# A change to a kernel

A Trainium2 kernel in raw Bass. Each change is traced through the code before it is run; then its result is given, and at the end why.

## The inputs

From the reference program:

~~~python
D_MODEL = 1024
BATCH = 1
SEQ = 256
DEPTH = 1
CHUNK = 64
ATTN_HEADS = 8
ATTN_KV_HEADS = 2
HEAD_DIM = 64
ATTN_WIDTH = ATTN_HEADS * HEAD_DIM
KV_WIDTH = ATTN_KV_HEADS * HEAD_DIM
ATTN_SCALE = HEAD_DIM ** -0.5
IDX_HEADS = 4
IDX_DIM = 64
IDX_ROPE_DIM = 32
IDX_SCALE = (IDX_HEADS ** -0.5) * (IDX_DIM ** -0.5)
IDX_TOPK_MAX = 256
QUERY_BLOCK = 128
POOL_GROUPS = 4
POOL_WINDOWS = (2, 4, 8, 16)
POOL_WIDTH = 512
POOL_GROUP_DIM = POOL_WIDTH // POOL_GROUPS
N_EXPERTS = 32
TOP_K = 4
EXPERT_DIM = D_MODEL
SWIGLU_ALPHA = 1.702
SWIGLU_LIMIT = 7.0
EXPERT_BLOCK = 256
ROPE_THETA = 10000.0
NORM_EPS = 1e-6
IN_SPLITS = (ATTN_WIDTH, KV_WIDTH, KV_WIDTH, IDX_HEADS * IDX_DIM, IDX_DIM, IDX_HEADS, POOL_WIDTH, D_MODEL, D_MODEL)
IN_WIDTH = ATTN_WIDTH + 2 * KV_WIDTH + IDX_HEADS * IDX_DIM + IDX_DIM + IDX_HEADS + POOL_WIDTH + 2 * D_MODEL
kernel_name = "hybrid_dsa_pool_moe_block"
_drawn_inputs = setup_inputs
def setup_inputs(seed: int = 0) -> dict:
    key = jax.random.key(seed)
    ks = jax.random.split(key, 24)
    L = DEPTH
    def normal(k, shape, scale):
        return jax.random.normal(k, shape, jnp.float32) * scale
    x = normal(ks[0], (BATCH, SEQ, D_MODEL), 1.0)
    offsets = jax.random.randint(ks[1], (BATCH, 1), 0, 16, dtype=jnp.int32) * CHUNK
    positions = jnp.arange(SEQ, dtype=jnp.int32)[None, :] + offsets
    return {
        "x": x,
        "positions": positions,
        "norm1_g": 1.0 + normal(ks[2], (L, D_MODEL), 0.05),
        "w_in": normal(ks[3], (L, D_MODEL, IN_WIDTH), D_MODEL ** -0.5),
        "q_norm_g": 1.0 + normal(ks[4], (L, HEAD_DIM), 0.05),
        "k_norm_g": 1.0 + normal(ks[5], (L, HEAD_DIM), 0.05),
        "idx_k_norm_g": 1.0 + normal(ks[6], (L, IDX_DIM), 0.05),
        "idx_k_norm_b": normal(ks[7], (L, IDX_DIM), 0.05),
        "w_branch_attn": normal(ks[8], (L, ATTN_WIDTH, D_MODEL), ATTN_WIDTH ** -0.5),
        "pool_mix_w": normal(ks[9], (L, POOL_GROUPS, POOL_GROUP_DIM, POOL_GROUP_DIM), POOL_GROUP_DIM ** -0.5),
        "pool_scale": 1.0 + normal(ks[10], (L, POOL_WIDTH), 0.05),
        "w_branch_pool": normal(ks[11], (L, POOL_WIDTH, D_MODEL), POOL_WIDTH ** -0.5),
        "w_out": normal(ks[12], (L, D_MODEL, D_MODEL), D_MODEL ** -0.5),
        "norm2_g": 1.0 + normal(ks[13], (L, D_MODEL), 0.05),
        "router_w": normal(ks[14], (L, D_MODEL, N_EXPERTS), D_MODEL ** -0.5),
        "router_b": normal(ks[15], (L, N_EXPERTS), 0.01),
        "w_gate_up": normal(ks[16], (L, N_EXPERTS, D_MODEL, 2 * EXPERT_DIM), D_MODEL ** -0.5),
        "b_gate_up": normal(ks[17], (L, N_EXPERTS, 2 * EXPERT_DIM), 0.02),
        "w_down": normal(ks[18], (L, N_EXPERTS, EXPERT_DIM, D_MODEL), EXPERT_DIM ** -0.5),
        "b_down": normal(ks[19], (L, N_EXPERTS, D_MODEL), 0.02),
    }
def setup_inputs(seed=0):
    import zlib
    import numpy as np
    out = dict(_drawn_inputs(seed))
    spreads = {}
    factors = {'q_norm_g': 2.762, 'b_gate_up': 5.549, 'b_down': 6.459}
    for name, (base, spread) in spreads.items():
        noise = np.random.default_rng([zlib.crc32(name.encode()), seed]).standard_normal(out[name].shape)
        drawn = base * np.exp(spread * noise) if base else spread * noise
        out[name] = __import__('jax').numpy.asarray(drawn.astype(out[name].dtype))
    for name, factor in factors.items():
        out[name] = (out[name] * factor).astype(out[name].dtype)
    return out
~~~

## The kernel

This version passes the check below. Parts that the changes do not touch are left out, as marked.

~~~python
import concourse.bass as bass
from concourse import mybir
from contextlib import ExitStack
P = 128
SEQ = 256
D = 1024
NB = SEQ // P
KC = D // P
HEADS, KV, HD = 8, 2, 64
IH, ID, IROPE = 4, 64, 32
CHUNK = 64
N_SEL = 64
GROUPS, PW = 4, 512
WINDOWS = (2, 4, 8, 16)
E, TOPK = 32, 4
T = 64
PAIRS = E // 2
BANK = 512
C_Q, C_K, C_QI, C_KI, C_POOL, C_GA, C_GP = 0, 512, 768, 1024, 1092, 1604, 2628
IN_W = 3652
EPS = 1e-6
SCALE = HD ** -0.5
IDX_SCALE = (IH ** -0.5) * (ID ** -0.5)
ALPHA, LIMIT = 1.702, 7.0
K_IDENT, K_TRI, K_ONES, K_IOTA, K_INVF = 0, 128, 256, 384, 448
K_W = 480
R_QG, R_KG, R_IG, R_IB, R_RB = 0, 64, 128, 192, 256
R_W = 288
P_G1, P_PS, P_G2 = 0, 8, 12
P_W = 20
SLOTS = 12
PRE_UNITS = 24
PAIR_UNITS = 24
UW = 2048
NEG_MASK = -3.0e38
REPL = -3.4e38
PAD = -3.39e38
BIG_RANK = 1.0e6
TWO_PI = 6.283185307179586
MAGIC = 12582912.0
def two_pi_parts():
    import numpy as np
    c1 = 6.28125
    c2 = float(np.float32(np.floor((TWO_PI - c1) * 2.0 ** 21) / 2.0 ** 21))
    c3 = float(np.float32(TWO_PI - c1 - c2))
    return c1, c2, c3
def block_kernel(nc, x_d, pos_d, w_in, w_a, w_b, w_out, mix_d, router_d, w_gu, w_dn, b_dn,
                 consts_d, bands_d, rows_d, cols_d, bgu_d, out_d):
    f32, i32 = mybir.dt.float32, mybir.dt.int32
    ALU = mybir.AluOpType
    ACT = mybir.ActivationFunctionType
    AX = mybir.AxisListType.X
    ctx = ExitStack()
    with ctx:
        def sb(name, width, dt=f32, parts=P):
            return ctx.enter_context(nc.sbuf_tensor(name, [parts, width], dt))
        def sem(name):
            return ctx.enter_context(nc.semaphore(name))
        def v3(ap, a):
            return ap.rearrange("p (a n) -> p a n", a=a)
        def v4(ap, a, b):
            return ap.rearrange("p (a b n) -> p a b n", a=a, b=b)
        ring = [sb(f"ring{s}", UW) for s in range(SLOTS)]
        consts = sb("consts", K_W)
        rows = sb("rows", R_W)
        cols = sb("cols", P_W)
        bgu_t = sb("bgu", E * KC * 2)
        small = sb("small", 256)
        x_t = sb("x", NB * D)
        xn_t = sb("xn", NB * D)
        hT_t = sb("hT", KC * SEQ)
# ... lines 72 to 82 left out
        rt_t = sb("rt", 2 * NB * SEQ)
        attnT_t = sb("attnT", 4 * SEQ)
        big = sb("big", 6144)
# ... lines 86 to 98 left out
        hT = v3(hT_t[:, :], KC)
# ... lines 100 to 112 left out
        PT = [big[:, 1024:2048].rearrange("p (k h q) -> p k h q", k=1, h=HEADS),
# ... lines 114 to 121 left out
        gu_sb = big[:, 2048:3072]
# ... lines 123 to 132 left out
        rw = v3(pool_t[:, 0:KC * E], KC)
        bank = [ctx.enter_context(nc.psum_tensor(f"bank{j}", [P, BANK], f32)) for j in range(8)]
        PAIR_BANKS = [(0, 1), (2, 3), (4, 5)]
        TB = [bank[6], bank[7]]
        unit_in = [sem(f"unit_in{s}") for s in range(SLOTS)]
        unit_used = [sem(f"unit_used{s}") for s in range(SLOTS)]
        x_in = [sem("x_in0"), sem("x_in1")]
        ident_in, cols_in, small_in, late_in = sem("ident_in"), sem("cols_in"), sem("small_in"), sem("late_in")
        rw_in, bd_in = sem("rw_in"), sem("bd_in")
        act_step, dve_step = sem("act_step"), sem("dve_step")
        xn_ready = sem("xn_ready")
        t_ready = sem("t_ready")
        t_read = [sem("t_read0"), sem("t_read1")]
        job_ready, job_read = sem("job_ready"), sem("job_read")
        gate_out = sem("gate_out")
        ms_ready, root_ready = sem("ms_ready"), sem("root_ready")
        trig_arg, trig_ready = sem("trig_arg"), sem("trig_ready")
        roped = sem("roped")
        relu_ready, relu_used = sem("relu_ready"), sem("relu_used")
        mixedT_ready = sem("mixedT_ready")
        att_masked, att_exp, prob_ready = sem("att_masked"), sem("att_exp"), sem("prob_ready")
        merged_ready, x2_ready, h2_ready = sem("merged_ready"), sem("x2_ready"), sem("h2_ready")
        lg_ready, ex_ready, gates_ready = sem("lg_ready"), sem("ex_ready"), sem("gates_ready")
        n_ready = sem("n_ready")
        out_done = sem("out_done")
        sel_ready, selg_ready, rank_down = sem("sel_ready"), sem("selg_ready"), sem("rank_down")
        gu_done = [sem("guA_done"), sem("guB_done")]
        gu_copied = [sem("guA_copied"), sem("guB_copied")]
        biased, clipped = sem("biased"), sem("clipped")
        sig_ready, act_ready = sem("sig_ready"), sem("act_ready")
        up_ready, prod_ready = sem("up_ready"), sem("prod_ready")
        down_done = sem("down_done")
        d_copied = [sem("d_copied0"), sem("d_copied1")]
        JOBS = ["TA0", "TA1", "S0", "S1", "G0", "G1", "TB0", "TB1", "X0", "X1", "Y0", "Y1", "Y2", "Y3"]
        done = {j: sem(f"{j}_done") for j in JOBS}
        read = {j: sem(f"{j}_read") for j in JOBS}
        groups = [(C_K, 512), (C_KI, 68), (C_Q, 512), (C_POOL, 512),
                  (C_GA, 512), (C_GA + 512, 512), (C_GP, 512), (C_GP + 512, 512)]
        def pre_unit_src(u):
            if u < 16:
                c0, n = groups[u // 2]
                k0 = 4 * (u % 2)
                return w_in[k0 * P:(k0 + 4) * P, c0:c0 + n].rearrange("(k p) n -> p k n", p=P), n * 4
            w, r0 = [(w_a, 16), (w_b, 18), (w_out, 20)][0 if u < 18 else 1 if u < 20 else 2]
            r = (u - r0) * 2 * P
            return w[r:r + 2 * P, :].rearrange("(k p) n -> p k n", p=P), 2 * D
        def pair_unit_src(p, u):
            if u < 16:
                row = (2 * p + u // 8) * D + (u % 8) * P
                return w_gu[bass.ds(row, P), :]
            j = u - 16
            row = (2 * p + j % 2) * D + (j // 2) * 2 * P
            return w_dn[bass.ds(row, 2 * P), :].rearrange("(k p) n -> p k n", p=P)
        (TJ_X, TJ_K, TJ_QI, TJ_KI, TJ_L0, TJ_L1, TJ_Q, TJ_MIX, TJ_POOL, TJ_S0, TJ_S1,
         TJ_P0, TJ_P1, TJ_O, TJ_M, TJ_H2, TJ_R, TJ_RANK, TJ_G) = (
            0, 4, 5, 6, 7, 9, 11, 25, 29, 13, 15, 19, 21, 27, 31, 35, 39, 40, 41)
        BJ_WA, BJ_WB, BJ_WO, BJ_BD = 8, 10, 12, 14
        def short_read(eng, n):
            eng.wait_ge(t_read[0], (n + 1) // 2)
            eng.wait_ge(t_read[1], n // 2)
        block = ctx.enter_context(nc.Block())
        @block.sync
        def _(sp):
            for b in range(NB):
                sp.dma_start(x[:, b, :], x_d[b * P:(b + 1) * P, :]).then_inc(x_in[b], 16)
            def pre_unit(u):
                s = u % SLOTS
                if u >= SLOTS:
                    sp.wait_ge(unit_used[s], u // SLOTS)
                src, w = pre_unit_src(u)
                k = 4 if u < 16 else 2
                sp.dma_start(v3(ring[s][:, 0:w], k), src).then_inc(unit_in[s], 16)
            def pair_unit(p, u, uses):
                s = u % SLOTS
                sp.wait_ge(unit_used[s], uses)
                dst = ring[s][:, :] if u < 16 else v3(ring[s][:, :], 2)
                sp.dma_start(dst, pair_unit_src(p, u)).then_inc(unit_in[s], 16)
            for u in range(PRE_UNITS):
                pre_unit(u)
            for u in range(SLOTS):
                pair_unit(0, u, PRE_UNITS // SLOTS)
            sp.wait_ge(n_ready, 1)
            n = sp.value_load(n_t[0:1, 0:1], min_val=PAIRS, max_val=4 * PAIRS)
            with sp.Fori(0, n - 1) as it:
                here = sp.snap(it % PAIRS)
                after = sp.snap((it + 1) % PAIRS)
                uses1 = sp.snap(2 * it + 3)
                uses2 = sp.snap(2 * it + 4)
                for u in range(SLOTS, PAIR_UNITS):
                    pair_unit(here, u, uses1)
                for u in range(SLOTS):
                    pair_unit(after, u, uses2)
            last_uses = sp.snap(2 * n + 1)
            for u in range(SLOTS, PAIR_UNITS):
                pair_unit(PAIRS - 1, u, last_uses)
            credit = sp.snap(n + 1)
            for j in range(4):
                b, h = j // 2, j % 2
                sp.wait_ge(read[f"Y{j}"], credit)
                sp.dma_start(out_d[b * P:(b + 1) * P, 512 * h:512 * h + 512], x[:, b, 512 * h:512 * h + 512]).then_inc(out_done, 16)
            sp.wait_ge(out_done, 64)
        @block.gpsimd
        def _(pool_e):
            pool_e.dma_start(consts[:, P:K_W], consts_d[:, P:K_W]).then_inc(small_in, 16)
            pool_e.dma_start(rows[:, :], rows_d.to_broadcast([P, R_W])).then_inc(small_in, 16)
            pool_e.dma_start(posi[:, :], pos_d).then_inc(small_in, 16)
            pool_e.dma_start(bands_t, bands_d).then_inc(late_in, 16)
            pool_e.dma_start(mixw, mix_d.rearrange("g c d -> c g d")).then_inc(late_in, 16)
            pool_e.dma_start(bgu_t[:, :], bgu_d).then_inc(late_in, 16)
            pool_e.wait_ge(t_ready, TJ_Q + 2)
            pool_e.dma_start(q_t[0:E, :], b_dn).then_inc(bd_in, 16)
            pool_e.wait_ge(t_ready, TJ_MIX + 2)
            pool_e.dma_start(rw, router_d.rearrange("(k p) e -> p k e", p=P)).then_inc(rw_in, 16)
        @block.scalar
        def _(act):
            steps = [0]
            def step(ins):
                steps[0] += 1
                ins.then_inc(act_step, 1)
                act.wait_ge(act_step, steps[0])
            def evac(dst, src, s):
                return nc.scalar.activation(dst, src, ACT.Copy).then_inc(s, 1)
            def root(col, n, which):
                act.wait_ge(ms_ready, which)
                nc.scalar.activation(small[:, col:col + n], small[:, col:col + n], ACT.Sqrt).then_inc(root_ready, 1)
            for j in JOBS:
                if j.startswith("Y"):
                    act.sem_inc(read[j], 1)
            for s in (*gu_copied, *d_copied, act_ready):
                act.sem_inc(s, 1)
            act.dma_start(ident, consts_d[:, 0:P]).then_inc(ident_in, 16)
            act.dma_start(cols[:, :], cols_d).then_inc(cols_in, 16)
            for b in range(NB):
                act.wait_ge(x_in[b], 16)
                nc.scalar.activation(xn[:, b, :], x[:, b, :], ACT.Square, accum_out=small[:, 128 + b:129 + b]).then_inc(xn_ready, 1)
# ... lines 268 to 272 left out
            def job(j, dst):
                for b in range(NB):
                    act.wait_ge(job_ready, 2 * j + b + 1)
                    n = groups[j][1]
                    src = bank[PAIR_BANKS[j % 3][b]][:, 0:n]
                    nc.scalar.activation(dst[:, b, :], src, ACT.Copy, scale=small[:, 128 + b:129 + b]).then_inc(job_read, 1)
            def gate_job(j, dst, half):
                for b in range(NB):
                    act.wait_ge(job_ready, 2 * j + b + 1)
                    src = bank[PAIR_BANKS[j % 3][b]][:, :]
                    nc.scalar.activation(dst[:, b, half * 512:half * 512 + 512], src, ACT.Sigmoid,
                                         scale=small[:, 128 + b:129 + b]).then_inc(job_read, 1)
            def tcopy(j, dst, n=BANK, func=ACT.Copy):
                act.wait_ge(t_ready, j + 1)
                src = TB[j % 2][:, 0:n]
                if len(dst.shape) == 3:
                    src = v3(src, dst.shape[1])
                if len(dst.shape) == 4:
                    src = v4(src, dst.shape[1], dst.shape[2])
                nc.scalar.activation(dst, src, func).then_inc(t_read[j % 2], 1)
# ... lines 293 to 333 left out
            for b in range(NB):
                nc.scalar.activation(xn[:, b, :], x[:, b, :], ACT.Copy, scale=small[:, 128 + b:129 + b]).then_inc(xn_ready, 1)
            act.wait_ge(lg_ready, 1)
            for b in range(NB):
                nc.scalar.activation(rt_t[:, 128 + 32 * b:160 + 32 * b], rt_t[:, 40 * b:40 * b + E], ACT.Exp,
                                     bias=small[:, 190 + b:191 + b]).then_inc(ex_ready, 1)
            act.wait_ge(t_ready, TJ_G + 1)
            nc.scalar.activation(rt_t[0:E, 256:256 + SEQ], TB[TJ_G % 2][0:E, 0:SEQ], ACT.Copy).then_inc(t_read[TJ_G % 2], 1)
            def take(j, dst, src, count):
                act.wait_ge(done[j], count)
                nc.scalar.activation(dst, src, ACT.Copy).then_inc(read[j], 1)
            def take_gather(count):
                for h in range(2):
                    take(f"G{h}", xg[:, h * 512:h * 512 + 512], TB[h][:, :], count)
            take_gather(1)
            act.wait_ge(n_ready, 1)
            n = act.value_load(n_t[0:1, 0:1], min_val=PAIRS, max_val=4 * PAIRS)
            with act.Fori(0, n) as it:
                c1 = act.snap(it + 1)
                c2 = act.snap(it + 2)
                c21 = act.snap(2 * it + 1)
                c22 = act.snap(2 * it + 2)
                def copy_gu(e, done_count):
                    act.wait_ge(gu_done[e], done_count)
                    for h in range(2):
                        ins = nc.scalar.activation(gu_sb[:, h * 512:h * 512 + 512], bank[2 * e + h][:, :], ACT.Copy)
                    ins.then_inc(gu_copied[e], 1)
                def sigmoid(count):
                    act.wait_ge(clipped, count)
                    nc.scalar.activation(sg, gu1[:, :, 0, :], ACT.Sigmoid, scale=ALPHA).then_inc(sig_ready, 1)
                copy_gu(0, c1)
                for h in range(2):
                    take(f"S{h}", selgT[:, h * P:h * P + P], TB[h][:, 0:P], c1)
                sigmoid(c21)
                copy_gu(1, c1)
                take_gather(c2)
                sigmoid(c22)
                act.wait_ge(down_done, c1)
                nc.scalar.activation(dsb[:, 0:512], bank[4][:, :], ACT.Copy).then_inc(d_copied[0], 1)
        @block.vector
        def _(dve):
            steps = [0]
            def step(ins):
                steps[0] += 1
                ins.then_inc(dve_step, 1)
                dve.wait_ge(dve_step, steps[0])
            V = nc.vector
            rdy = [0]
            def root_and_reciprocal(col, n, scale, which):
                V.tensor_scalar(small[:, col:col + n], small[:, col:col + n], scale, EPS, ALU.mult, ALU.add).then_inc(ms_ready, 1)
                dve.wait_ge(root_ready, 2 * which - 1)
                V.reciprocal(small[:, col:col + n], small[:, col:col + n]).then_inc(root_ready, 1)
                dve.wait_ge(root_ready, 2 * which)
            def gained(j, c0, b, gain):
                dve.wait_ge(t_ready, j + 1)
                g = cols[:, gain + c0:gain + c0 + 4].unsqueeze(2).to_broadcast([P, 4, P])
                V.tensor_tensor(hT[:, c0:c0 + 4, b * P:b * P + P], v3(TB[j % 2][:, :], 4), g, ALU.mult).then_inc(t_read[j % 2], 1)
            dve.wait_ge(cols_in, 16)
            for j in range(4):
                gained(TJ_X + j, 4 * (j % 2), j // 2, P_G1)
            dve.wait_ge(xn_ready, NB)
            root_and_reciprocal(128, 2, 1.0 / D, 1)
            dve.wait_ge(small_in, 48)
            posf = small[:, 188:190]
# ... lines 398 to 406 left out
            step(V.scalar_tensor_tensor(out=angs[4], in0=angs[0], scalar=-1.0, in1=angs[0], op0=ALU.mult, op1=ALU.max))
            V.tensor_scalar(angs[3], angs[4], -1.0, TWO_PI / 4, ALU.mult, ALU.add).then_inc(trig_arg, 1)
            cos = v3(cos_t, NB)
            sin = v3(sin_t, NB)
            def rope(src, outs, nh, half, stride):
                cb = cos[:, :, ::stride].unsqueeze(2).to_broadcast([P, NB, nh, half])
                sb_ = sin[:, :, ::stride].unsqueeze(2).to_broadcast([P, NB, nh, half])
# ... lines 414 to 423 left out
            def head_squares(src, nh, col):
                sq = big[:, 1024:1024 + NB * nh * HD].rearrange("p (b h n) -> p b h n", b=NB, h=nh)
                step(V.tensor_tensor(sq, src, src, ALU.mult))
                step(V.tensor_reduce(out=small[:, col:col + NB * nh], in_=big[:, 1024:1024 + NB * nh * HD].rearrange("p (a n) -> p a n", n=HD),
                                     op=ALU.add, axis=AX))
            def scaled(src, nh, col, gain):
                r = small[:, col:col + NB * nh].rearrange("p (b h) -> p b h", b=NB).unsqueeze(3).to_broadcast([P, NB, nh, HD])
                g = gain.unsqueeze(1).unsqueeze(1).to_broadcast([P, NB, nh, HD])
                step(V.tensor_tensor(src, src, r, ALU.mult))
                step(V.tensor_tensor(src, src, g, ALU.mult))
# ... lines 434 to 509 left out
            def tcopy(j, dst):
                dve.wait_ge(t_ready, j + 1)
                V.tensor_copy(dst, v3(TB[j % 2][:, :], 4)).then_inc(t_read[j % 2], 1)
# ... lines 513 to 521 left out
            def gated(j0, b, gate):
                j = j0 + b
                for h in range(2):
                    dve.wait_ge(job_ready, 2 * j + 1 + h)
                    V.tensor_tensor(gate[:, b, 512 * h:512 * h + 512], bank[PAIR_BANKS[j % 3][h]][:, :],
                                    gate[:, b, 512 * h:512 * h + 512], ALU.mult).then_inc(job_read, 1)
            for b in range(NB):
                gated(BJ_WA, b, siga)
            for b in range(NB):
                gated(BJ_WB, b, sigp)
                dve.wait_ge(job_read, 2 * (BJ_WB + b) + 2)
                V.tensor_tensor(siga[:, b, :], siga[:, b, :], sigp[:, b, :], ALU.add).then_inc(merged_ready, 1)
            for j in (1, 3):
                tcopy(TJ_M + j, hT[:, 4:8, (j // 2) * P:(j // 2) * P + P])
            for b in range(NB):
                j = BJ_WO + b
                for h in range(2):
                    dve.wait_ge(job_ready, 2 * j + 1 + h)
                    V.tensor_tensor(x[:, b, 512 * h:512 * h + 512], bank[PAIR_BANKS[j % 3][h]][:, :],
                                    x[:, b, 512 * h:512 * h + 512], ALU.add).then_inc(job_read, 1)
                dve.wait_ge(job_read, 2 * j + 2)
                dve.sem_inc(x2_ready, 1)
                if b == 0:
                    for g in range(2):
                        gained(TJ_H2 + g, 4 * g, 0, P_G2)
            for g in range(2):
                gained(TJ_H2 + 2 + g, 4 * g, 1, P_G2)
            dve.wait_ge(xn_ready, 2 * NB)
            root_and_reciprocal(128, 2, 1.0 / D, 4)
            lgp = v3(rt_t[:, 0:80], NB)
            rex = v3(rt_t[:, 128:192], NB)
            rwork = v3(rt_t[:, 192:256 + 16], NB)
            rwork = v3(rt_t[:, 512:592], NB)
            msk = v3(rt_t[:, 640:704], NB)
            gex = v3(rt_t[:, 704:768], NB)
            step(V.memset(lgp[:, :, E:E + 8], PAD))
            dve.wait_ge(t_ready, TJ_R + 1)
            lgs = v3(TB[TJ_R % 2][:, 0:SEQ], NB)[:, :, 0:E]
            for b in range(NB):
                ins = V.scalar_tensor_tensor(out=lgp[:, b, 0:E], in0=lgs[:, b, :], scalar=small[:, 128 + b:129 + b],
                                             in1=rows[:, R_RB:R_RB + E], op0=ALU.mult, op1=ALU.add)
            ins.then_inc(t_read[TJ_R % 2], 1)
            dve.wait_ge(t_read[TJ_R % 2], TJ_R // 2 + 1)
            tops = small[:, 204:220]
            for b in range(NB):
                step(V.max(out=tops[:, 8 * b:8 * b + 8], in_=lgp[:, b, 0:E]))
                step(V.memset(tops[:, 8 * b + TOPK:8 * b + 8], PAD))
            V.tensor_scalar(small[:, 190:192], v3(tops, NB)[:, :, 0], -1.0, None, ALU.mult).then_inc(lg_ready, 1)
            for b in range(NB):
                step(V.match_replace(out=rwork[:, b, :], in_to_replace=tops[:, 8 * b:8 * b + 8], in_values=lgp[:, b, :], imm_value=REPL))
            step(V.tensor_scalar(msk, rwork[:, :, 0:E], -3.395e38, None, ALU.is_lt))
            dve.wait_ge(ex_ready, 2)
# ... lines 574 to 578 left out
            step(V.tensor_scalar(notm, msk, -BIG_RANK, BIG_RANK, ALU.mult, ALU.add))
            dve.wait_ge(t_ready, TJ_RANK + 1)
            ranks = v3(TB[TJ_RANK % 2][:, 0:SEQ], NB)[:, :, 0:E]
            step(V.tensor_tensor(rank, ranks, notm, ALU.add))
# ... lines 583 to 585 left out
            for r in (2, 3):
                step(V.scalar_tensor_tensor(out=small[:, 223:224], in0=cnt, scalar=float(r * T), in1=small[:, 223:224], op0=ALU.is_gt, op1=ALU.add))
            V.tensor_scalar(n_t[:, :], small[:, 223:224], float(PAIRS), float(PAIRS), ALU.mult, ALU.add).then_inc(n_ready, 1)
            dve.wait_ge(n_ready, 1)
            dve.sem_inc(t_read[TJ_RANK % 2], 1)
            iota4 = iota.unsqueeze(1).unsqueeze(1).to_broadcast([P, NB, 2, T])
            def make_sel(p):
                r = rank[:, :, bass.ds(2 * p, 2)].unsqueeze(3).to_broadcast([P, NB, 2, T])
                V.tensor_tensor(sel, iota4, r, ALU.is_equal).then_inc(sel_ready, 1)
            def take_xgT(count):
                for h in range(2):
                    dve.wait_ge(done[f"X{h}"], count)
                    g = cols[:, P_G2 + 4 * h:P_G2 + 4 * h + 4].unsqueeze(2).to_broadcast([P, 4, P])
                    V.tensor_tensor(xgT[:, 4 * h:4 * h + 4, :], v3(TB[h][:, :], 4), g, ALU.mult).then_inc(read[f"X{h}"], 1)
            make_sel(0)
            for b in range(NB):
                j = BJ_BD + b
                dve.wait_ge(job_ready, 2 * j + 2)
                for h in range(2):
                    V.tensor_tensor(x[:, b, 512 * h:512 * h + 512], bank[PAIR_BANKS[j % 3][h]][:, :],
                                    x[:, b, 512 * h:512 * h + 512], ALU.add).then_inc(job_read, 1)
            dve.wait_ge(job_read, 2 * (BJ_BD + 2))
            take_xgT(1)
            n = dve.value_load(n_t[0:1, 0:1], min_val=PAIRS, max_val=4 * PAIRS)
            with dve.Fori(0, n) as it:
# ... lines 611 to 614 left out
                dve.wait_ge(sel_ready, c1)
                dve.wait_ge(read["Y3"], c1)
                g = gat[:, :, bass.ds(2 * here, 2)].unsqueeze(3).to_broadcast([P, NB, 2, T])
                V.tensor_tensor(selg, sel, g, ALU.mult).then_inc(selg_ready, 1)
# ... lines 619 to 621 left out
                dve.wait_ge(rank_down, c1)
                dve.wait_ge(done["G1"], c1)
                make_sel(after)
                def swiglu(e):
                    name = "AB"[e]
                    cnt = dve.snap(2 * it + 1 + e)
                    if e == 1:
                        dve.wait_ge(act_ready, dve.snap(2 * it + 2))
                    for h in range(2):
                        j = f"T{name}{h}"
                        dve.wait_ge(done[j], c1)
                        bias = bgu[:, bass.ds(2 * here + e, 1), 4 * h:4 * h + 4, :].rearrange("p e c g -> p (e c) g")
                        V.tensor_tensor(gu1[:, 4 * h:4 * h + 4, :, :], v4(TB[h][:, :], 4, 2),
                                        bias.unsqueeze(3).to_broadcast([P, 4, 2, T]), ALU.add).then_inc(read[j], 1)
                    for h in range(2):
                        dve.wait_ge(read[f"T{name}{h}"], c1)
                    V.tensor_scalar(gu1[:, :, 0, :], gu1[:, :, 0, :], LIMIT, None, ALU.min).then_inc(clipped, 1)
                    V.tensor_scalar(up1, gu1[:, :, 1, :], LIMIT, -LIMIT, ALU.min, ALU.max).then_inc(up_ready, 1)
                    dve.wait_ge(clipped, cnt)
                    dve.wait_ge(up_ready, cnt)
                    V.scalar_tensor_tensor(out=up1, in0=up1, scalar=1.0, in1=gu1[:, :, 0, :],
                                           op0=ALU.add, op1=ALU.mult).then_inc(prod_ready, 1)
                    dve.wait_ge(prod_ready, cnt)
                    dve.wait_ge(sig_ready, cnt)
                    V.tensor_tensor(actT[:, :, T * e:T * e + T], up1, sg, ALU.mult).then_inc(act_ready, 1)
                swiglu(0)
                swiglu(1)
                take_xgT(c2)
                dve.wait_ge(down_done, c1)
                V.tensor_copy(dsb[:, 512:1024], bank[5][:, :]).then_inc(d_copied[1], 1)
                for j in range(4):
                    b, h = j // 2, j % 2
# ... lines 654 to 657 left out
        def _(pe):
            MM = nc.tensor.matmul
            tj = [0]
            def t_job(j):
                assert j == tj[0], (j, tj[0])
                tj[0] += 1
                if j >= 2:
                    pe.wait_ge(t_read[j % 2], j // 2)
                return TB[j % 2]
            def transposes(j, srcs):
                dst = t_job(j)
                for k, s in enumerate(srcs):
                    ins = nc.tensor.transpose(dst[:, k * P:k * P + P], s, ident)
                ins.then_inc(t_ready, 1)
            def unit(u):
                s = u % SLOTS
                pe.wait_ge(unit_in[s], 16 * (u // SLOTS + 1))
                return ring[s]
            def free_unit(u, ins):
                ins.then_inc(unit_used[u % SLOTS], 1)
            def free_banks(j):
                if j >= 3:
                    pe.wait_ge(job_read, 2 * (j - 2))
# ... lines 681 to 698 left out
            def branch(b, j0, u0, nk, lhs, between=None):
                j = j0 + b
                free_banks(j)
                for k in range(nk):
                    if between is not None and k == nk // 2:
                        between()
                    u = u0 + k // 2
                    w = v3(unit(u)[:, :], 2)
                    for h in range(2):
                        ins = MM(bank[PAIR_BANKS[j % 3][h]][:, :], lhs[:, k, b * P:b * P + P], w[:, k % 2, 512 * h:512 * h + 512],
                                 start=k == 0, stop=k == nk - 1)
                        if k == nk - 1:
                            ins.then_inc(job_ready, 1)
                    if b == NB - 1 and k % 2 == 1 and k < nk - 1:
                        free_unit(u, ins)
                if b == NB - 1:
                    pe.wait_ge(job_ready, 2 * (j0 + NB))
                    pe.sem_inc(unit_used[(u0 + nk // 2 - 1) % SLOTS], 1)
            pe.wait_ge(ident_in, 16)
            for b in range(NB):
                pe.wait_ge(x_in[b], 16)
                for g in range(2):
                    transposes(TJ_X + 2 * b + g, [x[:, b, (4 * g + k) * P:(4 * g + k + 1) * P] for k in range(4)])
            short_read(pe, TJ_X + 4)
            for j in range(4):
# ... lines 724 to 730 left out
            for b in range(NB):
                nk = P * (b + 1)
                for par in range(2):
                    dst = t_job((TJ_L0, TJ_L1)[b] + par)
                    for i in range(2):
                        h = 2 * i + par
                        r = 64 * (h % 2)
                        ins = MM(dst[:, i * nk:i * nk + nk], qiT[r:r + 64, h // 2, b * P:b * P + P], kiT_t[r:r + 64, 0:nk],
                                 start=True, stop=True)
                    ins.then_inc(t_ready, 1)
            projection(4)
            pe.wait_ge(roped, 4)
# ... lines 743 to 776 left out
            for b in range(NB):
                dst = t_job(TJ_O + b)
                for kv in range(KV):
                    for par in range(2):
                        for kb in range(b + 1):
                            h0 = 4 * kv + par
                            ins = MM(dst[64 * par:64 * par + 64, kv * 2 * P:(kv + 1) * 2 * P],
                                     kvqi[:, kb, P + 64 * kv:P + 64 * kv + 64], PT[b][:, kb, h0:h0 + 3:2, :],
                                     start=kb == 0, stop=kb == b)
                ins.then_inc(t_ready, 1)
            for j in range(2):
                dst = t_job(TJ_POOL + j)
                for i in range(2):
                    g = 2 * j + i
                    ins = MM(dst[:, i * SEQ:(i + 1) * SEQ], mixw[:, g, :], mixedT[:, g, :], start=True, stop=True)
                ins.then_inc(t_ready, 1)
            for b in range(NB):
                branch(b, BJ_WA, 16, 4, attnT)
# ... lines 795 to 797 left out
            def turn_merged(b):
                pe.wait_ge(merged_ready, b + 1)
                for g in range(2):
                    transposes(TJ_M + 2 * b + g, [siga[:, b, (4 * g + k) * P:(4 * g + k + 1) * P] for k in range(4)])
            def turn_x2(b):
                pe.wait_ge(x2_ready, b + 1)
                for g in range(2):
                    transposes(TJ_H2 + 2 * b + g, [x[:, b, (4 * g + k) * P:(4 * g + k + 1) * P] for k in range(4)])
            turn_merged(0)
            short_read(pe, TJ_M + 2)
            branch(0, BJ_WO, 20, 8, hT, lambda: turn_merged(1))
            short_read(pe, TJ_M + 4)
            branch(1, BJ_WO, 20, 8, hT, lambda: turn_x2(0))
            turn_x2(1)
            pe.wait_ge(rw_in, 16)
            dst = t_job(TJ_R)
            short_read(pe, TJ_H2 + 4)
            for b in range(NB):
                for k in range(KC):
                    ins = MM(dst[:, b * P:b * P + E], hT[:, k, b * P:b * P + P], rw[:, k, :], start=k == 0, stop=k == KC - 1)
            ins.then_inc(t_ready, 1)
            pe.wait_ge(gates_ready, 1)
            dst = t_job(TJ_RANK)
            msk = v3(rt_t[:, 640:704], NB)
            MM(dst[:, 0:E], tri, msk[:, 0, :], start=True, stop=True)
            MM(dst[:, P:P + E], ones, msk[:, 0, :], start=True, stop=False)
            MM(dst[:, P:P + E], tri, msk[:, 1, :], start=False, stop=True)
            MM(dst[:, SEQ:SEQ + E], ones, msk[:, 0, :], start=True, stop=False)
            MM(dst[:, SEQ:SEQ + E], ones, msk[:, 1, :], start=False, stop=True).then_inc(t_ready, 1)
            dst = t_job(TJ_G)
            for b in range(NB):
                ins = MM(dst[0:E, b * P:b * P + P], gat[:, b, :], ident, start=True, stop=True)
            ins.then_inc(t_ready, 1)
            pe.wait_ge(bd_in, 16)
            short_read(pe, TJ_G + 1)
            pe.wait_ge(xn_ready, 3 * NB)
            def gather(count):
                pe.wait_ge(sel_ready, count)
                for h in range(2):
                    for b in range(NB):
                        ins = MM(TB[h][:, :], selb[:, b * P:b * P + P], xn[:, b, 512 * h:512 * h + 512], start=b == 0, stop=b == NB - 1)
                    ins.then_inc(done[f"G{h}"], 1)
            def turn(name, src, h):
                for k in range(4):
                    c = 4 * h + k
                    ins = nc.tensor.transpose(TB[h][:, k * P:k * P + P], src[:, c * P:c * P + P], ident)
                ins.then_inc(done[f"{name}{h}"], 1)
            gather(1)
            for b in range(NB):
                j = BJ_BD + b
                free_banks(j)
                for h in range(2):
                    MM(bank[PAIR_BANKS[j % 3][h]][:, :], rt_t[0:E, 256 + b * P:256 + b * P + P], bd_sb[:, 512 * h:512 * h + 512],
                       start=True, stop=True).then_inc(job_ready, 1)
            for h in range(2):
                pe.wait_ge(read["G0"], 1)
                pe.wait_ge(read["G1"], 1)
                turn("X", xg, h)
            pe.wait_ge(job_read, 2 * (BJ_BD + 2))
            n = pe.value_load(n_t[0:1, 0:1], min_val=PAIRS, max_val=4 * PAIRS)
            with pe.Fori(0, n) as it:
                c1 = pe.snap(it + 1)
                c2 = pe.snap(it + 2)
                a3 = pe.snap(2 * it + 3)
                in1 = pe.snap(32 * it + 48)
                in2 = pe.snap(32 * it + 64)
                def gate_up(e, k):
                    u = 8 * e + k
                    s = u % SLOTS
                    pe.wait_ge(unit_in[s], in1 if u < SLOTS else in2)
                    for h in range(2):
                        for g in range(2):
                            ins = MM(bank[2 * e + h][T * g:T * g + T, :], xgT[:, k, T * e:T * e + T],
                                     ring[s][:, D * g + 512 * h:D * g + 512 * h + 512], start=k == 0, stop=k == KC - 1)
                    ins.then_inc(unit_used[s], 1)
                pe.wait_ge(read["X0"], c1)
                pe.wait_ge(read["X1"], c1)
                pe.wait_ge(gu_copied[0], c1)
                for k in range(KC):
                    gate_up(0, k)
                pe.wait_ge(unit_used[7], pe.snap(2 * it + 3))
                pe.sem_inc(gu_done[0], 1)
                pe.wait_ge(gu_copied[1], c1)
                for k in range(2):
                    gate_up(1, k)
                pe.wait_ge(gu_copied[0], c2)
                pe.wait_ge(read["Y2"], c1)
                turn("TA", gu_sb, 0)
                pe.wait_ge(read["Y3"], c1)
                turn("TA", gu_sb, 1)
                pe.wait_ge(selg_ready, c1)
                for b in range(NB):
                    pe.wait_ge(read[f"TA{b}"], c1)
                    nc.tensor.transpose(TB[b][:, 0:P], selgb[:, b * P:b * P + P], ident).then_inc(done[f"S{b}"], 1)
                for k in range(2, KC):
                    gate_up(1, k)
                pe.wait_ge(unit_used[3], pe.snap(2 * it + 4))
                pe.sem_inc(gu_done[1], 1)
                pe.wait_ge(read["S0"], c1)
                pe.wait_ge(read["S1"], c1)
                gather(c2)
                pe.wait_ge(gu_copied[1], c2)
                for h in range(2):
                    pe.wait_ge(read[f"G{h}"], c2)
                    turn("TB", gu_sb, h)
                for h in range(2):
                    pe.wait_ge(read[f"TB{h}"], c1)
                    turn("X", xg, h)
                pe.wait_ge(act_ready, a3)
                pe.wait_ge(d_copied[0], c1)
                pe.wait_ge(d_copied[1], c1)
                for k2 in range(KC // 2):
                    ws = []
                    for e in range(2):
                        u = 16 + 2 * k2 + e
                        pe.wait_ge(unit_in[u % SLOTS], in2)
                        ws.append(v3(ring[u % SLOTS][:, :], 2))
                    for k in range(2):
                        c = 2 * k2 + k
                        for h in range(2):
                            for e in range(2):
                                ins = MM(bank[4 + h][T * e:T * e + T, :], actT[:, c, T * e:T * e + T],
                                         ws[e][:, k, 512 * h:512 * h + 512], start=c == 0, stop=c == KC - 1)
                                if k == 1 and h == 1:
                                    ins.then_inc(unit_used[(16 + 2 * k2 + e) % SLOTS], 1)
                pe.wait_ge(unit_used[SLOTS - 1], pe.snap(2 * it + 4))
                pe.sem_inc(down_done, 1)
                pe.wait_ge(d_copied[0], c2)
                pe.wait_ge(d_copied[1], c2)
                for j in range(4):
                    b, h = j // 2, j % 2
                    if b == 0:
                        pe.wait_ge(read[f"X{h}"], c2)
                    else:
                        pe.wait_ge(read[f"Y{h}"], c2)
                    MM(TB[h][:, :], selgT[:, b * P:b * P + P], dsb[:, 512 * h:512 * h + 512],
                       start=True, stop=True).then_inc(done[f"Y{j}"], 1)
def constant_tables():
    import numpy as np
# ... lines 937 to 950 left out
def kernel(**inputs):
# ... lines 952 to 957 left out
    rows = np.concatenate([a[k].reshape(-1) for k in ("q_norm_g", "k_norm_g", "idx_k_norm_g", "idx_k_norm_b", "router_b")])
# ... lines 959 to 971 left out
    args = [nc.dram_tensor(k, v.shape, mb.dt.from_np(v.dtype), kind="ExternalInput").ap() for k, v in arrays.items()]
    out = nc.dram_tensor("out_dram", (SEQ, D), mb.dt.float32, kind="ExternalOutput").ap()
# ... lines 974 to 977 left out
~~~

## The check

Each version is built for the chip and then run in the instruction-level simulator with its race detector on. The run must end, and the outputs must be finite and agree with the reference within bounds. A version can fail by a data race, a semaphore race, a deadlock, NaN or inf, wrong values, a read of memory that it has not written, or a refusal by the build. The simulator fills memory that was never written with NaN and refuses most reads of bytes that still belong to an earlier tile.

## Change 1, to the kernel above

~~~diff
--- before.py
+++ after.py
@@ -139,26 +139,26 @@
         x_in = [sem("x_in0"), sem("x_in1")]
         ident_in, cols_in, small_in, late_in = sem("ident_in"), sem("cols_in"), sem("small_in"), sem("late_in")
         rw_in, bd_in = sem("rw_in"), sem("bd_in")
-        act_step, dve_step = sem("act_step"), sem("dve_step")
+        dve_step = sem("dve_step")
         xn_ready = sem("xn_ready")
+        warm_ready = sem("warm_ready")
         t_ready = sem("t_ready")
         t_read = [sem("t_read0"), sem("t_read1")]
         job_ready, job_read = sem("job_ready"), sem("job_read")
-        gate_out = sem("gate_out")
         ms_ready, root_ready = sem("ms_ready"), sem("root_ready")
         trig_arg, trig_ready = sem("trig_arg"), sem("trig_ready")
         roped = sem("roped")
         relu_ready, relu_used = sem("relu_ready"), sem("relu_used")
         mixedT_ready = sem("mixedT_ready")
         att_masked, att_exp, prob_ready = sem("att_masked"), sem("att_exp"), sem("prob_ready")
-        merged_ready, x2_ready, h2_ready = sem("merged_ready"), sem("x2_ready"), sem("h2_ready")
+        merged_ready, x2_ready = sem("merged_ready"), sem("x2_ready")
         lg_ready, ex_ready, gates_ready = sem("lg_ready"), sem("ex_ready"), sem("gates_ready")
         n_ready = sem("n_ready")
         out_done = sem("out_done")
         sel_ready, selg_ready, rank_down = sem("sel_ready"), sem("selg_ready"), sem("rank_down")
         gu_done = [sem("guA_done"), sem("guB_done")]
-        gu_copied = [sem("guA_copied"), sem("guB_copied")]
-        biased, clipped = sem("biased"), sem("clipped")
+        gu_copied = [[sem(f"gu{e}{h}_copied") for h in range(2)] for e in "AB"]
+        clipped = sem("clipped")
         sig_ready, act_ready = sem("sig_ready"), sem("act_ready")
         up_ready, prod_ready = sem("up_ready"), sem("prod_ready")
         down_done = sem("down_done")
@@ -185,7 +185,7 @@
             return w_dn[bass.ds(row, 2 * P), :].rearrange("(k p) n -> p k n", p=P)
         (TJ_X, TJ_K, TJ_QI, TJ_KI, TJ_L0, TJ_L1, TJ_Q, TJ_MIX, TJ_POOL, TJ_S0, TJ_S1,
          TJ_P0, TJ_P1, TJ_O, TJ_M, TJ_H2, TJ_R, TJ_RANK, TJ_G) = (
-            0, 4, 5, 6, 7, 9, 11, 25, 29, 13, 15, 19, 21, 27, 31, 35, 39, 40, 41)
+            0, 4, 5, 6, 7, 9, 11, 25, 29, 13, 15, 19, 21, 27, 31, (35, 38), (37, 40), 41, 42)
         BJ_WA, BJ_WB, BJ_WO, BJ_BD = 8, 10, 12, 14
         def short_read(eng, n):
             eng.wait_ge(t_read[0], (n + 1) // 2)
@@ -245,20 +245,13 @@
             pool_e.dma_start(rw, router_d.rearrange("(k p) e -> p k e", p=P)).then_inc(rw_in, 16)
         @block.scalar
         def _(act):
-            steps = [0]
-            def step(ins):
-                steps[0] += 1
-                ins.then_inc(act_step, 1)
-                act.wait_ge(act_step, steps[0])
-            def evac(dst, src, s):
-                return nc.scalar.activation(dst, src, ACT.Copy).then_inc(s, 1)
             def root(col, n, which):
                 act.wait_ge(ms_ready, which)
                 nc.scalar.activation(small[:, col:col + n], small[:, col:col + n], ACT.Sqrt).then_inc(root_ready, 1)
             for j in JOBS:
                 if j.startswith("Y"):
                     act.sem_inc(read[j], 1)
-            for s in (*gu_copied, *d_copied, act_ready):
+            for s in (*gu_copied[0], *gu_copied[1], *d_copied, act_ready):
                 act.sem_inc(s, 1)
             act.dma_start(ident, consts_d[:, 0:P]).then_inc(ident_in, 16)
             act.dma_start(cols[:, :], cols_d).then_inc(cols_in, 16)
@@ -353,21 +346,19 @@
                 c2 = act.snap(it + 2)
                 c21 = act.snap(2 * it + 1)
                 c22 = act.snap(2 * it + 2)
-                def copy_gu(e, done_count):
-                    act.wait_ge(gu_done[e], done_count)
-                    for h in range(2):
-                        ins = nc.scalar.activation(gu_sb[:, h * 512:h * 512 + 512], bank[2 * e + h][:, :], ACT.Copy)
-                    ins.then_inc(gu_copied[e], 1)
+                def copy_gu(e):
+                    act.wait_ge(gu_done[e], c1)
+                    nc.scalar.activation(gu_sb[:, 0:512], bank[2 * e][:, :], ACT.Copy).then_inc(gu_copied[e][0], 1)
                 def sigmoid(count):
                     act.wait_ge(clipped, count)
                     nc.scalar.activation(sg, gu1[:, :, 0, :], ACT.Sigmoid, scale=ALPHA).then_inc(sig_ready, 1)
-                copy_gu(0, c1)
+                copy_gu(0)
                 for h in range(2):
                     take(f"S{h}", selgT[:, h * P:h * P + P], TB[h][:, 0:P], c1)
                 sigmoid(c21)
-                copy_gu(1, c1)
+                copy_gu(1)
+                sigmoid(c22)
                 take_gather(c2)
-                sigmoid(c22)
                 act.wait_ge(down_done, c1)
                 nc.scalar.activation(dsb[:, 0:512], bank[4][:, :], ACT.Copy).then_inc(d_copied[0], 1)
         @block.vector
@@ -378,7 +369,6 @@
                 ins.then_inc(dve_step, 1)
                 dve.wait_ge(dve_step, steps[0])
             V = nc.vector
-            rdy = [0]
             def root_and_reciprocal(col, n, scale, which):
                 V.tensor_scalar(small[:, col:col + n], small[:, col:col + n], scale, EPS, ALU.mult, ALU.add).then_inc(ms_ready, 1)
                 dve.wait_ge(root_ready, 2 * which - 1)
@@ -388,6 +378,7 @@
                 dve.wait_ge(t_ready, j + 1)
                 g = cols[:, gain + c0:gain + c0 + 4].unsqueeze(2).to_broadcast([P, 4, P])
                 V.tensor_tensor(hT[:, c0:c0 + 4, b * P:b * P + P], v3(TB[j % 2][:, :], 4), g, ALU.mult).then_inc(t_read[j % 2], 1)
+            V.memset(big[:, 1024:1536], 0.0).then_inc(warm_ready, 1)
             dve.wait_ge(cols_in, 16)
             for j in range(4):
                 gained(TJ_X + j, 4 * (j % 2), j // 2, P_G1)
@@ -543,9 +534,9 @@
                 dve.sem_inc(x2_ready, 1)
                 if b == 0:
                     for g in range(2):
-                        gained(TJ_H2 + g, 4 * g, 0, P_G2)
+                        gained(TJ_H2[0] + g, 4 * g, 0, P_G2)
             for g in range(2):
-                gained(TJ_H2 + 2 + g, 4 * g, 1, P_G2)
+                gained(TJ_H2[1] + g, 4 * g, 1, P_G2)
             dve.wait_ge(xn_ready, 2 * NB)
             root_and_reciprocal(128, 2, 1.0 / D, 4)
             lgp = v3(rt_t[:, 0:80], NB)
@@ -555,15 +546,13 @@
             msk = v3(rt_t[:, 640:704], NB)
             gex = v3(rt_t[:, 704:768], NB)
             step(V.memset(lgp[:, :, E:E + 8], PAD))
-            dve.wait_ge(t_ready, TJ_R + 1)
-            lgs = v3(TB[TJ_R % 2][:, 0:SEQ], NB)[:, :, 0:E]
-            for b in range(NB):
-                ins = V.scalar_tensor_tensor(out=lgp[:, b, 0:E], in0=lgs[:, b, :], scalar=small[:, 128 + b:129 + b],
-                                             in1=rows[:, R_RB:R_RB + E], op0=ALU.mult, op1=ALU.add)
-            ins.then_inc(t_read[TJ_R % 2], 1)
-            dve.wait_ge(t_read[TJ_R % 2], TJ_R // 2 + 1)
             tops = small[:, 204:220]
             for b in range(NB):
+                j = TJ_R[b]
+                dve.wait_ge(t_ready, j + 1)
+                V.scalar_tensor_tensor(out=lgp[:, b, 0:E], in0=TB[j % 2][:, 0:E], scalar=small[:, 128 + b:129 + b],
+                                       in1=rows[:, R_RB:R_RB + E], op0=ALU.mult, op1=ALU.add).then_inc(t_read[j % 2], 1)
+                dve.wait_ge(t_read[j % 2], j // 2 + 1)
                 step(V.max(out=tops[:, 8 * b:8 * b + 8], in_=lgp[:, b, 0:E]))
                 step(V.memset(tops[:, 8 * b + TOPK:8 * b + 8], PAD))
             V.tensor_scalar(small[:, 190:192], v3(tops, NB)[:, :, 0], -1.0, None, ALU.mult).then_inc(lg_ready, 1)
@@ -625,6 +614,8 @@
                 def swiglu(e):
                     name = "AB"[e]
                     cnt = dve.snap(2 * it + 1 + e)
+                    dve.wait_ge(gu_done[e], c1)
+                    V.tensor_copy(gu_sb[:, 512:1024], bank[2 * e + 1][:, :]).then_inc(gu_copied[e][1], 1)
                     if e == 1:
                         dve.wait_ge(act_ready, dve.snap(2 * it + 2))
                     for h in range(2):
@@ -714,6 +705,9 @@
                 if b == NB - 1:
                     pe.wait_ge(job_ready, 2 * (j0 + NB))
                     pe.sem_inc(unit_used[(u0 + nk // 2 - 1) % SLOTS], 1)
+            pe.wait_ge(warm_ready, 1)
+            for k in range(8):
+                MM(bank[5][:, 0:P], big[:, 1024:1152], big[:, 1024:1152], start=True, stop=True)
             pe.wait_ge(ident_in, 16)
             for b in range(NB):
                 pe.wait_ge(x_in[b], 16)
@@ -802,20 +796,21 @@
             def turn_x2(b):
                 pe.wait_ge(x2_ready, b + 1)
                 for g in range(2):
-                    transposes(TJ_H2 + 2 * b + g, [x[:, b, (4 * g + k) * P:(4 * g + k + 1) * P] for k in range(4)])
+                    transposes(TJ_H2[b] + g, [x[:, b, (4 * g + k) * P:(4 * g + k + 1) * P] for k in range(4)])
             turn_merged(0)
             short_read(pe, TJ_M + 2)
             branch(0, BJ_WO, 20, 8, hT, lambda: turn_merged(1))
             short_read(pe, TJ_M + 4)
             branch(1, BJ_WO, 20, 8, hT, lambda: turn_x2(0))
-            turn_x2(1)
             pe.wait_ge(rw_in, 16)
-            dst = t_job(TJ_R)
-            short_read(pe, TJ_H2 + 4)
-            for b in range(NB):
+            for b in range(NB):
+                if b == 1:
+                    turn_x2(1)
+                dst = t_job(TJ_R[b])
+                short_read(pe, TJ_H2[b] + 2)
                 for k in range(KC):
-                    ins = MM(dst[:, b * P:b * P + E], hT[:, k, b * P:b * P + P], rw[:, k, :], start=k == 0, stop=k == KC - 1)
-            ins.then_inc(t_ready, 1)
+                    ins = MM(dst[:, 0:E], hT[:, k, b * P:b * P + P], rw[:, k, :], start=k == 0, stop=k == KC - 1)
+                ins.then_inc(t_ready, 1)
             pe.wait_ge(gates_ready, 1)
             dst = t_job(TJ_RANK)
             msk = v3(rt_t[:, 640:704], NB)
@@ -859,6 +854,7 @@
                 c1 = pe.snap(it + 1)
                 c2 = pe.snap(it + 2)
                 a3 = pe.snap(2 * it + 3)
+                a4 = pe.snap(2 * it + 4)
                 in1 = pe.snap(32 * it + 48)
                 in2 = pe.snap(32 * it + 64)
                 def gate_up(e, k):
@@ -872,36 +868,38 @@
                     ins.then_inc(unit_used[s], 1)
                 pe.wait_ge(read["X0"], c1)
                 pe.wait_ge(read["X1"], c1)
-                pe.wait_ge(gu_copied[0], c1)
+                for h in range(2):
+                    pe.wait_ge(gu_copied[0][h], c1)
                 for k in range(KC):
                     gate_up(0, k)
-                pe.wait_ge(unit_used[7], pe.snap(2 * it + 3))
+                pe.wait_ge(unit_used[7], a3)
                 pe.sem_inc(gu_done[0], 1)
-                pe.wait_ge(gu_copied[1], c1)
+                for h in range(2):
+                    pe.wait_ge(gu_copied[1][h], c1)
                 for k in range(2):
                     gate_up(1, k)
-                pe.wait_ge(gu_copied[0], c2)
-                pe.wait_ge(read["Y2"], c1)
-                turn("TA", gu_sb, 0)
-                pe.wait_ge(read["Y3"], c1)
-                turn("TA", gu_sb, 1)
+                for h in range(2):
+                    pe.wait_ge(read[f"Y{2 + h}"], c1)
+                    pe.wait_ge(gu_copied[0][h], c2)
+                    turn("TA", gu_sb, h)
                 pe.wait_ge(selg_ready, c1)
                 for b in range(NB):
                     pe.wait_ge(read[f"TA{b}"], c1)
                     nc.tensor.transpose(TB[b][:, 0:P], selgb[:, b * P:b * P + P], ident).then_inc(done[f"S{b}"], 1)
                 for k in range(2, KC):
                     gate_up(1, k)
-                pe.wait_ge(unit_used[3], pe.snap(2 * it + 4))
+                pe.wait_ge(unit_used[3], a4)
                 pe.sem_inc(gu_done[1], 1)
-                pe.wait_ge(read["S0"], c1)
-                pe.wait_ge(read["S1"], c1)
+                for h in range(2):
+                    pe.wait_ge(read[f"S{h}"], c1)
+                    pe.wait_ge(gu_copied[1][h], c2)
+                    turn("TB", gu_sb, h)
+                for h in range(2):
+                    pe.wait_ge(read[f"TB{h}"], c1)
                 gather(c2)
-                pe.wait_ge(gu_copied[1], c2)
                 for h in range(2):
                     pe.wait_ge(read[f"G{h}"], c2)
-                    turn("TB", gu_sb, h)
-                for h in range(2):
-                    pe.wait_ge(read[f"TB{h}"], c1)
+                for h in range(2):
                     turn("X", xg, h)
                 pe.wait_ge(act_ready, a3)
                 pe.wait_ge(d_copied[0], c1)
@@ -920,7 +918,7 @@
                                          ws[e][:, k, 512 * h:512 * h + 512], start=c == 0, stop=c == KC - 1)
                                 if k == 1 and h == 1:
                                     ins.then_inc(unit_used[(16 + 2 * k2 + e) % SLOTS], 1)
-                pe.wait_ge(unit_used[SLOTS - 1], pe.snap(2 * it + 4))
+                pe.wait_ge(unit_used[SLOTS - 1], a4)
                 pe.sem_inc(down_done, 1)
                 pe.wait_ge(d_copied[0], c2)
                 pe.wait_ge(d_copied[1], c2)
~~~

### Trace

1. The diff, hunk by hunk.
 - Semaphores: `act_step`, `gate_out`, `h2_ready`, `biased` go; `warm_ready` comes; `gu_copied` becomes a 2x2 list `[e][h]`.
 - TJ table: `TJ_H2=(35,38)`, `TJ_R=(37,40)`, `TJ_RANK=41`, `TJ_G=42`, so RANK and G change TB bank.
 - ACT helpers `step` and `evac` go; the credits now cover four `gu_copied` semaphores.
 - ACT loop: `copy_gu` copies only columns 0:512 from bank `2*e`; `sigmoid(c22)` precedes `take_gather(c2)`.
 - DVE: memset of `big[:,1024:1536]`; `gained` uses the new job numbers; the logits loop reads one router job per block.
 - DVE `swiglu`: copies bank `2*e+1` into `gu_sb[:,512:1024]`.
 - PE head: eight warm-up matmuls into bank[5].
 - PE router: one TB job per block, `turn_x2(1)` between them.
 - PE loop: per-half waits, TB turns before `gather(c2)`, `a4` named.

2. Removed names. In the printed lines nothing else uses `act_step`, `gate_out`, `h2_ready`, `biased`, `evac` or `rdy`. Whether an omitted line in 293 to 333 calls ACT's `step` cannot be seen, and nothing is concluded from it.

3. Warm-up. Are its bytes written before they are read? DVE fills 1024:1536, PE waits `warm_ready` 1 and reads 1024:1152. Output is 128 fp32 columns of bank[5], which is legal. Bank[5]'s next user is projection job 2, also on PE; the Trainium skill's TensorE page has matmuls start and complete in program order. DVE later overwrites `big[:,1024:...]` in `head_squares`, but DVE first waits `t_ready` in `gained(TJ_X + j...)`, raised by transposes queued after the warm-up. That closes the overwrite.

4. Job numbering on PE. `t_job` asserts consecutive numbers. `turn_merged` uses 31,32 and 33,34; `turn_x2(0)` uses 35,36; router block 0 uses 37; `turn_x2(1)` uses 38,39; router block 1 uses 40; then 41, 42. The assertion holds.

5. Slot waits for those jobs, from `pe.wait_ge(t_read[j % 2], j // 2)`.
 - Job 35, TB[1]: t_read1 >= 17, odd jobs 1 to 33.
 - Job 36, TB[0]: t_read0 >= 18, even jobs 0 to 34.
 - Job 37, TB[1]: t_read1 >= 18, which needs job 35 read.
 - Job 38, TB[0]: t_read0 >= 19, which needs job 36 read.
 - Job 39, TB[1]: t_read1 >= 19, which needs job 37 read.
 - Job 40, TB[0]: t_read0 >= 20, which needs job 38 read.
 The reader of 37, the router result of block 0, must therefore run before job 39 can be issued.

6. Where does DVE read job 37? In program order:
 - in the `BJ_WO` loop at b=0: `gained(TJ_H2[0] + g, ...)`, jobs 35 and 36;
 - at b=1: the residual add, then `dve.sem_inc(x2_ready, 1)`, giving x2_ready 2;
 - `for g in range(2): gained(TJ_H2[1] + g, 4 * g, 1, P_G2)`, jobs 38 and 39;
 - `dve.wait_ge(xn_ready, 2 * NB)`, `root_and_reciprocal`, memset of `lgp`;
 - only then `j = TJ_R[b]`, with `dve.wait_ge(t_ready, 38)` and the read of TB[1] that increments t_read1.
 So 37 is read after 39 in DVE's stream.

7. Trip through the values. Jobs 35 and 36 finish: t_ready = 37. DVE reads them: t_read1 = 18, t_read0 = 19. PE passes `t_job(37)` and `short_read(pe, 37)`, whose demands are t_read0 >= 19 and t_read1 >= 18. The router matmuls finish: t_ready = 38. PE then enters `turn_x2(1)` (`x2_ready` 2 is reached, since DVE's b=1 adds wait only on `job_ready`), passes `t_job(38)` with t_read0 = 19 and turns job 38: t_ready = 39. DVE's `gained(38, ...)` runs: t_read0 = 20. PE now stands at `t_job(39)`, wanting t_read1 >= 19 while it is 18. DVE stands at `gained(39, ...)`, `dve.wait_ge(t_ready, 40)`, while t_ready is 39.

8. Could another increment lift t_read1 to 19? Every printed reader gives one increment per job, and odd jobs 1 to 35 give 18. The passing numbering required exactness: `dve.wait_ge(t_read[TJ_R % 2], TJ_R // 2 + 1)` asked 20 for job 39, meaning its own read is the twentieth, which would guard nothing if spare increments existed. ACT's next printed t_read increment is for `TJ_G`, after `act.wait_ge(t_ready, TJ_G + 1)` = 43, out of reach. Could another engine raise t_ready? Only PE jobs do. The two waits hold each other: a circle, independent of timing.

9. RANK and G, briefly. Job 41 uses TB[1], job 42 TB[0]; both readers index by `TJ_RANK % 2` and `TJ_G % 2`, and `short_read(pe, 43)` asks 22 and 21, matching 22 even and 21 odd jobs. The counts are sound but lie beyond the stall.

10. The split copy. DVE reads bank 1 or 3 while ACT reads bank 0 or 2, so no bank is shared. Does DVE overwrite `gu_sb[:,512:1024]` under the TA turn? `gu_done[1]` follows `pe.wait_ge(unit_used[3], a4)`; slot 3 gets u=3 and u=15 each trip, so from 2 it reaches 2*it+4 at the last `gate_up(1, 7)`, which completes after the earlier TA transposes. Closed. `gu_copied[e][1]` starts at 1 by ACT; DVE's increment needs `gu_done[e]`, which PE raises only after waiting that credit, so the increments are ordered.

11. Loop reordering. `sigmoid(c22)` overwrites `sg`; `clipped` reaches c22 only after DVE's `act_ready` wait of 2*it+2, the completion of the first `sg` read. TB turns wait `read S{h}`, and `gather(c2)` waits both `read TB{h}`. `sel_ready` c2 comes from `make_sel(after)` before `swiglu(0)`. No further circle appears here.

12. Weighing. The warm-up, the split copy and the loop reorder close. The router split does not: PE's job 39 needs DVE's read of job 37, and DVE's read of job 37 is queued behind its read of job 39. This is met on every schedule, before the expert loop and before any output. The forecast is a deadlock between PE at `t_job(39)` and DVE at `gained(39, ...)`.

Verdict before the run: it deadlocks (chance of passing: 2 in 100).

### Result

The version deadlocked.

~~~text
DeadlockException: Deadlock detected!
simulate(): machine quiescent with 18 timeline(s) still parked — deadlock:
  Core 0: PE waits for DVE, DVE waits for PE.
  The program has branches, so an instruction said to be still to come may never run.
  Core 0: PE is stuck at I-1560 (Matmult, kernel.py:661): t_read1 (Sem137) is 18 and must be >= 19. DVE I-873 (TensorTensor, kernel.py:380) would add 1, but DVE
~~~

## Trying a fix

Steps 6 and 7 found it: PE's stuck wait is job 39's `t_read1` 18 of 19, held back by DVE's late read of job 37; the cut message ends at DVE. This repair reads 37 before `gained` 39, with its scale ready, keeping the router split.

~~~diff
--- before.py
+++ after.py
@@ -536,6 +536,4 @@
                     for g in range(2):
                         gained(TJ_H2[0] + g, 4 * g, 0, P_G2)
-            for g in range(2):
-                gained(TJ_H2[1] + g, 4 * g, 1, P_G2)
             dve.wait_ge(xn_ready, 2 * NB)
             root_and_reciprocal(128, 2, 1.0 / D, 4)
@@ -549,4 +547,7 @@
             tops = small[:, 204:220]
             for b in range(NB):
+                if b == 1:
+                    for g in range(2):
+                        gained(TJ_H2[1] + g, 4 * g, 1, P_G2)
                 j = TJ_R[b]
                 dve.wait_ge(t_ready, j + 1)
~~~

DVE now reads 37, 38, 39, 40 in PE's order, so `t_read1` reaches 19 before job 39 is needed. The risk is the earlier `xn_ready` wait: ACT's left-out squares likely need only `x2_ready` 2, which DVE has already given. `hT` block 1 is free after job 13. The memset of `lgp` also moves ahead, after the same `job_ready` waits. The expert loop never ran and may hide a second fault, but its order traces clean. Chance of passing: 88 in 100.

The patched version passed the check.

The pass confirms that reading job 37 before `gained` of job 39 ends the circle and that no second fault fails the check; the patched version was not run on a chip. ACT's squares in left-out lines were guessed at. The patch cures. The read of job 39 has to follow the read of job 37, and in this patch with it `root_and_reciprocal`, which gives that read its scale. Two orders in the patch are not needed: job 38's read could have stayed before `root_and_reciprocal`, and job 39's read does not have to follow block 0's `V.max`.

## Why change 1 failed

The rule comes from the code: `t_job(j)` runs `pe.wait_ge(t_read[j % 2], j // 2)`, so a TB slot is reused only after all earlier jobs of that parity are read, and the reader must take its jobs in an order that lets PE go on. Before the change the one router job came after all four x2 transposes, and DVE read the five in that same order.

A chip would hang too (not run): the waits are the program's own, and the Trainium skill's page on debugging hangs lists unsatisfiable semaphore waits as a cause.

The trace in hindsight. Step 6 decided it, and step 7's values hold. The counts of step 5 (17, 18, 18, 19, 19, 20), of step 9 (22 and 21) and of step 10 (2*it+4) also hold. The result settles step 8's doubt about spare increments: there were none. Step 2 left ACT's `step` in unprinted lines open; the program built, and the patched version, which also lacks that helper, passed. Steps 3, 10 and 11, on the warm-up, split copy and reordered loop, are supported by the patched version, which keeps them.

To carry over. When a job is split and renumbered over alternating PSUM slots, list the reading engine's jobs in its program order, and check that no job's read is queued behind a wait for a job that can be issued only after that read has freed its slot. That is the next job on the same slot or any job that the writing engine issues after it.
